# A change to a kernel

A Trainium2 kernel in Tile for eight cores. Each change is traced through the code before it is run; then its result is given, and at the end why.

## The inputs

From the reference program:

~~~python
D_MODEL = 1024
BATCH = 1
SEQ = 512
DEPTH = 1
DEC_BATCH = 1
DEC_SEQ = 256
PAST_LEN = 128
GRID_W = 64
EPS = 1e-6
POOL_WIDTH = D_MODEL // 2
POOL_WINDOWS = (2, 4, 8, 16)
POOL_GROUPS = len(POOL_WINDOWS)
POOL_GROUP_DIM = POOL_WIDTH // POOL_GROUPS
HEAD_DIM = 64
N_Q_HEADS = 8
N_KV_HEADS = 2
GQA_GROUP = N_Q_HEADS // N_KV_HEADS
ATTN_WIDTH = N_Q_HEADS * HEAD_DIM
KV_WIDTH = N_KV_HEADS * HEAD_DIM
MIX_WIDTH = POOL_WIDTH + ATTN_WIDTH
IN_WIDTH = POOL_WIDTH + ATTN_WIDTH + 2 * KV_WIDTH
ROPE_HALF = HEAD_DIM // 2
ROPE_THETA = 10000.0
ATTN_SCALE = 1.0 / math.sqrt(HEAD_DIM)
Q_BLOCK = 128
PEER_HEADS = 8
PEER_NKEYS = 128
PEER_EXPERTS = PEER_NKEYS * PEER_NKEYS
PEER_KEY_DIM = 256
PEER_HALF = PEER_KEY_DIM // 2
PEER_TOPK = 16
PEER_CHUNK = 128
kernel_name = "hymba_pool_gqa_peer_encoder"
_drawn_inputs = setup_float32
def setup_float32(seed: int = 0) -> dict:
    key = jax.random.key(0)
    ks = jax.random.split(key, 15)
    f32 = jnp.float32
    nrm = lambda k, shape, s: jax.random.normal(k, shape, f32) * s
    return {
        "x_prompt": nrm(ks[0], (BATCH, SEQ, D_MODEL), 1.0),
        "x_sample": nrm(ks[1], (DEC_BATCH, DEC_SEQ, D_MODEL), 1.0),
        "norm1_g": 1.0 + nrm(ks[2], (DEPTH, D_MODEL), 0.02),
        "w_in": nrm(ks[3], (DEPTH, D_MODEL, IN_WIDTH), D_MODEL ** -0.5),
        "pool_w": nrm(ks[4], (DEPTH, POOL_GROUPS, POOL_GROUP_DIM, POOL_GROUP_DIM), POOL_GROUP_DIM ** -0.5),
        "pool_scale": 1.0 + nrm(ks[5], (DEPTH, POOL_WIDTH), 0.02),
        "q_norm_g": 1.0 + nrm(ks[6], (DEPTH, HEAD_DIM), 0.02),
        "k_norm_g": 1.0 + nrm(ks[7], (DEPTH, HEAD_DIM), 0.02),
        "w_out": nrm(ks[8], (DEPTH, MIX_WIDTH, D_MODEL), MIX_WIDTH ** -0.5),
        "norm2_g": 1.0 + nrm(ks[9], (DEPTH, D_MODEL), 0.02),
        "peer_wq": nrm(ks[10], (DEPTH, D_MODEL, PEER_HEADS * PEER_KEY_DIM), D_MODEL ** -0.5),
        "peer_subkeys": nrm(ks[11], (DEPTH, PEER_HEADS, 2, PEER_NKEYS, PEER_HALF), PEER_HALF ** -0.5),
        "peer_u": nrm(ks[12], (DEPTH, PEER_EXPERTS, D_MODEL), D_MODEL ** -0.5),
        "peer_v": nrm(ks[13], (DEPTH, PEER_EXPERTS, D_MODEL), PEER_HEADS ** -0.5),
    }
def setup_float32(seed=0):
    import zlib
    import numpy as np
    out = dict(_drawn_inputs(seed))
    spreads = {}
    factors = {'norm1_g': 2.779, 'pool_scale': 8.216, 'q_norm_g': 8.0, 'k_norm_g': 8.0, 'norm2_g': 21.362}
    for name, (base, spread) in spreads.items():
        noise = np.random.default_rng([zlib.crc32(name.encode()), seed]).standard_normal(out[name].shape)
        drawn = base * np.exp(spread * noise) if base else spread * noise
        out[name] = __import__('jax').numpy.asarray(drawn.astype(out[name].dtype))
    for name, factor in factors.items():
        out[name] = (out[name] * factor).astype(out[name].dtype)
    return out
def setup_inputs():
    return {k: jnp.asarray(v).astype(jnp.bfloat16) for k, v in setup_float32(0).items()}
~~~

## The kernel

This version passes the check below. Parts that the changes do not touch are left out, as marked.

~~~python
import numpy as np
from concourse import mybir, bass
F32 = mybir.dt.float32
F16 = mybir.dt.float16
BF16 = mybir.dt.bfloat16
I32 = mybir.dt.int32
ALU = mybir.AluOpType
ACTF = mybir.ActivationFunctionType
AX = mybir.AxisListType
GROUPS = [list(range(8))]
NC = 8
PP, SS = 64, 32
T = PP + SS
EPS = 1e-6
WINDOWS = (2, 4, 8, 16)
STAIR = ((0, 1, 16), (1, 2, 8), (2, 4, 5), (4, 8, 3), (8, 16, 1))
NCAND = sum((a1 - a0) * n for a0, a1, n in STAIR)
def input_shard_spec():
    chip = ("core_a", "core_b", "hbm")
    return {
        "peer_wq": (None, None, chip),
        "peer_subkeys": (None, chip, None, None, None),
    }
SORD = np.concatenate([np.arange(0, SS, 2), np.arange(1, SS, 2)])
def rope_tables():
    inv = 1.0 / (10000.0 ** (np.arange(0, 32, 2, dtype=np.float32) / 32))
    tab = np.zeros((NC, T, 128), np.float32)
    for c in range(NC):
        pos = np.concatenate([PP * c + np.arange(PP), SS * c + SORD])
        row, col = (pos // 64).astype(np.float32), (pos % 64).astype(np.float32)
        ar, ac = row[:, None] * inv, col[:, None] * inv
        cos = np.concatenate([np.cos(ar), np.cos(ar), np.cos(ac), np.cos(ac)], 1)
        sin = np.concatenate([-np.sin(ar), np.sin(ar), -np.sin(ac), np.sin(ac)], 1)
        tab[c] = np.concatenate([cos, sin], 1)
    return tab
# ... lines 36 to 55 left out
def bc(ap, shape, axis):
    return ap.unsqueeze(axis).to_broadcast(shape)
def kernel(tc, ins, outs):
    nc = tc.nc
    v, s, g, pe, sp = nc.vector, nc.scalar, nc.gpsimd, nc.tensor, nc.sync
# ... lines 61 to 67 left out
    with ExitStack() as es:
# ... lines 69 to 72 left out
        pb = mixer_psum.enter_context(tc.psum_pool(name="psB", bufs=4))
        kvP_all = big.tile([128, 2, NC, PP], F16, name="kvP_all")
        kvS_all = big.tile([128, 2, NC, SS], F16, name="kvS_all")
        xnP_all = big.tile([128, NC, 8, PP], F16, name="xnP_all")
        xnS_all = big.tile([128, NC, 8, SS], F16, name="xnS_all")
        selP = big.tile([128, 3, PP], F16, name="selP")
        selS = big.tile([128, 3, SS], F16, name="selS")
        G_all = [big.tile([128, NC, 256], F16, name=f"G_all{j}") for j in range(4)]
        rcv = [big.tile([128, NC, 128], F16, name=f"rcv{j}") for j in range(4)]
        xnP_f, xnS_f = (t[:].rearrange("p r k t -> p (r k t)").bitcast(BF16) for t in (xnP_all, xnS_all))
        fin_all = [(xnP_f if j < 4 else xnS_f)[:, 1024 * (j % 4):1024 * (j % 4) + 1024].rearrange("p (r c) -> p r c", r=NC)
                   for j in range(6)]
        shared = [kvP_all, kvS_all, xnP_all, xnS_all, selP, selS] + G_all + rcv
        cc = es.enter_context(tc.collective(replica_groups=GROUPS, sems=6 + 16, shared_outs=[t[:] for t in shared]))
        es.enter_context(tc.manual_schedule())
        sems = iter(cc.sems)
        def send(dst_ap, src_ap, **pat):
            sem = next(sems)
            n = cc.remote_dma_broadcast_einops(dst_ap, src_ap, remote_sem=sem, **pat)
            return lambda: cc.wait_inc(sem, n, acquire=[dst_ap])
        r0 = es.enter_context(tc.sbuf_pool(name="route0", bufs=1))
        qT2 = [r0.tile([128, 2, n * NC], F16, name=f"qT2{n}") for n in (PP, SS)]
        skT = r0.tile([128, 2, 128], BF16, name="skT")
        iotai = r0.tile([128, 4, 128], I32, name="iotai")
        adiag = r0.tile([128, 4 * 8 * 32], BF16, name="adiag")
        wqt = big.tile([128, 8, 256], BF16, name="wqt")
        def head_q(psum, tag, dst, src, n, hfs=(0, 1)):
            for hf in hfs:
                ps = psum.tile([128, n], F32, name="qps", tag=tag)
                for k in range(8):
                    pe.matmul(ps[:], wqt[:, k, hf * 128:(hf + 1) * 128], src[:, :, k, :], start=k == 0, stop=k == 7)
                s.copy(dst[:, hf, :], ps[:])
        sE = r0.tile([128, 6, 2, 128], I32, name="sE")
        sv = r0.tile([128, 6, 2, 16], F32, name="sv")
        def top(psum, tag, tl, src):
            ps = psum.tile([128, 2, 2, 128], F32, name="sps", tag=tag)
            for jj, t in enumerate(tl):
                for hf in (0, 1):
                    pe.matmul(ps[:, jj, hf, :], src[:, hf, (t % 4) * 128:(t % 4) * 128 + 128], skT[:, hf, :], start=True, stop=True)
            v.scalar_tensor_tensor(sE[:, tl[0]:tl[0] + 2].rearrange("p a c b -> p (a c b)"),
                                   ps[:].bitcast(I32).rearrange("p a c b -> p (a c b)"), -128,
                                   iotai[:].rearrange("p a b -> p (a b)"), ALU.bitwise_and, ALU.bitwise_or)
            rows = [(sE[:, t, hf, :].bitcast(F32), sv[:, t, hf, :]) for t in tl for hf in (0, 1)]
            tmp = [r0.tile([128, 128], F32, name="tmp", tag="tmp", bufs=4) for _ in rows]
            for row, o in rows:
                v.max(out=o[:, 0:8], in_=row)
            for (row, o), t in zip(rows, tmp):
                v.match_replace(out=t[:], in_to_replace=o[:, 0:8], in_values=row, imm_value=-3.0e38)
            for (row, o), t in zip(rows, tmp):
                v.max(out=o[:, 8:16], in_=t[:])
        def route_a(t0, n):
            svn = sv[:, t0:t0 + n]
            svi = svn.bitcast(I32)
            c1 = r0.tile([128, n, 16], I32, name=f"c1{n}")
            c2 = r0.tile([128, n, 16], I32, name=f"c2{n}")
            v.tensor_scalar(c1[:], svi[:, :, 0, :], 127, 7, ALU.bitwise_and, ALU.logical_shift_left)
            v.tensor_scalar(c2[:], svi[:, :, 1, :], 127, None, ALU.bitwise_and)
            mx = r0.tile([128, n, 1], F32, name=f"mx{n}")
            v.tensor_scalar(mx[:], svn[:, :, 0, 0:1], 1.0 / 64, None, ALU.add)
            d1 = r0.tile([128, n, 16], F32, name=f"d1{n}")
            d2 = r0.tile([128, n, 16], F32, name=f"d2{n}")
            v.tensor_tensor(d1[:], svn[:, :, 0, :], mx[:].to_broadcast([128, n, 16]), ALU.subtract)
            v.tensor_tensor(d2[:], svn[:, :, 1, :], svn[:, :, 1, 0:1].to_broadcast([128, n, 16]), ALU.subtract)
            cand = r0.tile([128, n, NCAND], F32, name=f"cand{n}")
            code = r0.tile([128, n, NCAND], I32, name=f"code{n}")
            off = 0
            for a0, a1, nb in STAIR:
                na = a1 - a0
                shp = [128, n, na, nb]
                for dst, p1, p2, op in ((cand, d1, d2, ALU.add), (code, c1, c2, ALU.bitwise_or)):
                    v.tensor_tensor(dst[:, :, off:off + na * nb].rearrange("p h (a b) -> p h a b", a=na),
                                    p1[:, :, a0:a1].unsqueeze(3).to_broadcast(shp),
                                    p2[:, :, 0:nb].unsqueeze(2).to_broadcast(shp), op)
                off += na * nb
            v.scalar_tensor_tensor(cand[:].bitcast(I32).rearrange("p a b -> p (a b)"),
                                   cand[:].bitcast(I32).rearrange("p a b -> p (a b)"), -16384,
                                   code[:].rearrange("p a b -> p (a b)"), ALU.bitwise_and, ALU.bitwise_or)
            cv = r0.tile([128, n, 16], F32, name=f"cv{n}")
            rest = r0.tile([128, n, NCAND], F32, name=f"rest{n}")
            for h in range(n):
                v.max(out=cv[:, h, 0:8], in_=cand[:, h, :])
            for h in range(n):
                v.match_replace(out=rest[:, h, :], in_to_replace=cv[:, h, 0:8], in_values=cand[:, h, :], imm_value=-3.0e38)
            for h in range(n):
                v.max(out=cv[:, h, 8:16], in_=rest[:, h, :])
            cw = r0.tile([128, n, 16], F32, name=f"cw{n}")
            v.tensor_scalar(cw[:].bitcast(I32), cv[:].bitcast(I32), -16384, 8192, ALU.bitwise_and, ALU.bitwise_or)
            return cv, cw, n
        def route_b(cv, cw, n):
            th = r0.tile([128, n, 16], F32, name=f"th{n}")
            s.activation(th[:], cw[:], ACTF.Tanh, scale=0.5)
            cvi = cv[:].bitcast(I32)
            ii = r0.tile([128, 2, n, 16], I32, name=f"ii{n}")
            v.tensor_scalar(ii[:, 0], cvi, 7, 127, ALU.logical_shift_right, ALU.bitwise_and)
            v.tensor_scalar(ii[:, 1], cvi, 127, None, ALU.bitwise_and)
            sel_t = r0.tile([128, n, 3, 16], F16, name=f"sel_t{n}")
            v.tensor_copy(sel_t[:, :, 0:2, :].rearrange("p h i k -> p i h k"), ii[:])
            v.tensor_scalar(cw[:], th[:], -1.0, 1.0, ALU.mult, ALU.add)
            v.reciprocal(cw[:], cw[:])
            v.scalar_tensor_tensor(cw[:].rearrange("p a b -> p (a b)"), th[:].rearrange("p a b -> p (a b)"), 1.0,
                                   cw[:].rearrange("p a b -> p (a b)"), ALU.add, ALU.mult)
            zs = r0.tile([128, n, 1], F32, name=f"zs{n}")
            v.tensor_reduce(zs[:], cw[:], AX.X, ALU.add)
            v.reciprocal(zs[:], zs[:])
            v.tensor_tensor(sel_t[:, :, 2, :], cw[:], zs[:].to_broadcast([128, n, 16]), ALU.mult)
            return sel_t
        def route_c(psum, tag, sel_t, n, dst, eng):
            own_n = n * 128 // NC
            pts = psum.tile([48, n, 128], F16, name="pts", tag=tag)
            for i in range(n):
                pe.transpose(pts[:, i, :], sel_t[:, i].rearrange("p i k -> p (i k)"), id16)
            selT = r0.tile([48, NC, own_n], F16, name=f"selT{n}")
            (s.copy if eng is s else v.tensor_copy)(selT[:], pts[:].rearrange("p a (b t) -> p (a b) t", t=own_n))
            return send(dst[:], selT[:].rearrange("p s t -> p (s t)"), rearrange="R (i k) (S t) -> S (R k) i t", sizes={"i": 3})
        mixer = ExitStack()
        mp = mixer.enter_context(tc.sbuf_pool(name="mixer", bufs=1))
        s.preload_act_table_set("natural_log_exp_and_others")
        id16t = cp.tile([128, 128], F16, name="id16t")
        s.dma_start(out=id16t[:], in_=id16_d[:])
        id16 = id16t[:]
        wA = big.tile([128, 8, 1280], BF16, name="wA", tag="wA")
# ... lines 194 to 197 left out
        x = mp.tile([128, 1024], BF16, name="x")
        rope = mp.tile([T, 128], F32, name="rope")
        s.dma_start(out=rope[:], in_=rope_d[bass.ds(pid, 1), :, :].rearrange("o p f -> (o p) f"))
        xh = mp.tile([32, 1024], BF16, name="xh")
        grow = [cp.tile([8, 128], BF16, name=f"grow{i}") for i in range(3)]
        pid = pid_of_sp = sp.partition_id()
        sp.dma_start(out=x[0:PP, :], in_=xp[0, bass.ds(pid * PP, PP), :])
# ... lines 205 to 209 left out
        sp.dma_start(out=wA[:, 0:4, 0:512], in_=wi_r[:, 0:4, 0:512])
        pw = mp.tile([128, 4, 128], BF16, name="pw")
        sp.dma_start(out=pw[:], in_=pool_w[0].rearrange("g i o -> i g o"))
        qkg = cp.tile([T, 2, 64], BF16, name="qkg")
        def load_g(i, nm, n):
            g.dma_start(out=grow[i][0:n, :], in_=ins[nm][0, :].rearrange("(k p) -> k p", p=128))
# ... lines 216 to 224 left out
        band = mp.tile([128, 4, T], F16, name="band")
        g.dma_start(out=band[:], in_=band_d[bass.ds(pid_g, 1), :, :, :].rearrange("o p w f -> (o p) w f"))
        pid_sp = pid_of_sp
        def own(t, a0, n):
            r = t[0].rearrange("(c a p) d -> c p a d", c=NC, p=128)
            return r[bass.ds(pid_sp, 1), :, a0:a0 + n, :].rearrange("o p a d -> (o p) a d")
        uR = []
# ... lines 232 to 235 left out
        ux = [big.tile([128, 2, 1024], BF16, name="ux", tag="uraw", bufs=3) for _ in range(2)]
        uR += [t[:, i, :] for t in ux for i in range(2)]
        def load_u(eng, i):
            if i < 4:
                f = G_all[i][:].rearrange("p r f -> p (r f)").bitcast(BF16).rearrange("p (a d) -> p a d", a=2)
                eng.dma_start(out=f, in_=own(u, 2 * i, 2))
            elif i < 6:
                for a in (2 * i, 2 * i + 1):
                    eng.dma_start(out=uR[a].rearrange("p (a d) -> p a d", a=1), in_=own(u, a, 1))
            else:
                eng.dma_start(out=ux[i - 6][:], in_=own(u, 2 * i, 2))
        wB = big.tile([128, 8, 1024], BF16, name="wB", tag="wB")
        wo_r = w_out[0].rearrange("(k p) n -> p k n", p=128)
        skR = big.tile([128, 2, 128], BF16, name="skR")
        eps = cp.tile([128, 1], F32, name="eps")
        v.memset(eps[:], EPS)
        ln64 = cp.tile([128, 1], F32, name="ln64")
        v.memset(ln64[:], -4.1588830833596715)
        ones = cp.tile([128, 128], BF16, name="ones")
        v.memset(ones[:], 1.0)
        idb = cp.tile([128, 128], BF16, name="idb")
        idf = cp.tile([128, 128], F32, name="idf")
        iota8 = cp.tile([128, 128, 8], F16, name="iota8")
        uT = [big.tile([128, 8, 128], BF16, name=f"uT{a}") for a in range(16)]
        half = [0]
        def fill(eng, n=1):
            for _ in range(n):
                a, h = divmod(half[0], 2)
                if a == 16:
                    return
                pt = pb.tile([128, 4, 128], BF16, name="ptu", tag="b")
                for k in range(4):
                    pe.transpose(pt[:, k, :], uR[a][:, (4 * h + k) * 128:(4 * h + k + 1) * 128], idb[:])
                (s.copy if eng is s else v.tensor_copy)(uT[a][:, 4 * h:4 * h + 4], pt[:])
                half[0] += 1
        wsrc = mp.tile([128, 512], BF16, name="wsrc")
        v.memset(wsrc[:], 0.0)
        def warm(n):
            pt = pb.tile([128, 512], F32, name="warm", tag="b")
            for _ in range(n):
                pe.matmul(pt[:], wsrc[:, 0:128], wsrc[:], start=True, stop=True)
        warm(8)
        x1s = cp.tile([128, T, 8], F32, name="x1s")
        xnTP = cp.tile([128, 8, PP], F16, name="xnTP")
        xnTS = cp.tile([128, 8, SS], F16, name="xnTS")
        kvT = [cp.tile([128, 2, n], F16, name=f"kvT{n}") for n in (PP, SS)]
        with mixer:
            v.tensor_copy(idb[:], id16)
            v.tensor_copy(idf[:], id16)
            def modsum(n, nm):
                f = cp.tile([128, n], F32, name=nm + "f")
                v.tensor_reduce(f[:], id16.rearrange("p (r q) -> p q r", q=n), AX.X, ALU.add)
                h = cp.tile([128, n], F16, name=nm)
                v.tensor_copy(h[:], f[:])
                return h
# ... lines 291 to 293 left out
            def gain(i, n):
                pg = pb.tile([128, n], BF16, name="pg", tag="b")
                pe.transpose(pg[:], grow[i][0:n, :], idb[0:n, 0:n])
                gT = cp.tile([128, n], F32, name=f"gT{i}")
                v.tensor_copy(gT[:], pg[:])
                return gT[:]
            g1 = gain(0, 8)
            hT = []
            for i in (0, 1):
                xT = pb.tile([128, 4, T], F32, name="xT", tag="b")
                for k in range(4):
                    pe.matmul(xT[:, k, :], x[0:T, (4 * i + k) * 128:(4 * i + k + 1) * 128], id16[0:T, 0:T], start=True, stop=True)
                h = mp.tile([128, 4, 128], F16, name=f"hT{i}")
                v.tensor_tensor(h[:, :, 0:T], xT[:], bc(g1[:, 4 * i:4 * i + 4], [128, 4, T], 2), ALU.mult)
                hT.append(h)
            junk = mp.tile([128, 1024], BF16, name="junk")
            ss1 = mp.tile([T, 1], F32, name="ss1")
            s.activation(junk[0:T, :], x[0:T, :], ACTF.Square, accum_out=ss1[:])
            L1 = mp.tile([T, 1], F32, name="L1")
            s.activation(L1[:], ss1[:], ACTF.Ln, scale=1.0 / 1024, bias=eps[0:T, :])
            rsq = mp.tile([T, 1], F32, name="rsq")
            s.activation(rsq[:], L1[:], ACTF.Exp, scale=-1.0, bias=ln64[0:T, :])
            rs1 = mp.tile([T, 1], F32, name="rs1")
            s.activation(rs1[:], L1[:], ACTF.Exp, scale=-0.5)
            lrs = mp.tile([T, 1], F32, name="lrs")
            v.tensor_scalar(lrs[:], L1[:], -0.5, None, ALU.mult)
            tabs = [mp.tile([T, 2, 64], F32, name=f"tabs{i}") for i in (0, 1)]
            def make_tabs(i, sc):
                v.scalar_tensor_tensor(tabs[i][:, 0, :], rope[:, 0:64], sc, qkg[:, i, :], ALU.mult, ALU.mult)
                for b in (0, 1):
                    f = lambda ap, bb: ap.rearrange("p (c b f) -> p c b f", c=2, b=2)[:, :, bb, :]
                    v.scalar_tensor_tensor(f(tabs[i][:, 1, :], b), f(rope[:, 64:128], b), sc, f(qkg[:, i, :], 1 - b),
                                           ALU.mult, ALU.mult)
# ... lines 327 to 329 left out
            zK = pb.tile([T, 256], F32, name="zK", tag="b")
            for k in range(8):
                pe.matmul(zK[:], hT[k // 4][:, k % 4, 0:T], wA[:, k, 1024:1280], start=k == 0, stop=k == 7)
            def rope_parts(z, nh, ti, nm, between=None):
                t1 = mp.tile([T, nh, 64], F32, name="t1" + nm)
                t2 = mp.tile([T, nh, 64], F32, name="t2" + nm)
# ... lines 336 to 345 left out
            def head_scale(ss, nh, nm):
                rr = mp.tile([T, nh], F32, name="rr" + nm)
                s.activation(rr[:], ss, ACTF.Ln, scale=rsq[:], bias=eps[0:T, :])
                s.activation(rr[:], rr[:], ACTF.Exp, scale=-0.5, bias=lrs[:])
                return rr
            kv16 = mp.tile([T, 2, 128], F16, name="kv16")
            ssk = mp.tile([T, 2], F32, name="ssk")
# ... lines 353 to 358 left out
            zQ = [pb.tile([T, 256], F32, name=f"zQ{hh}", tag="b") for hh in (0, 1)]
            ptk = pb.tile([128, 2, T], F16, name="ptk", tag="b")
# ... lines 361 to 367 left out
            xhT = pb.tile([128, 8, 32], F32, name="xhT", tag="b")
            for k in range(8):
                pe.matmul(xhT[:, k, :], xh[:, k * 128:(k + 1) * 128], id16[0:32, 0:32], start=True, stop=True)
            v.tensor_copy(kvT[0][:], ptk[:, :, 0:PP])
            v.tensor_copy(kvT[1][:], ptk[:, :, PP:T])
            v.memset(wA[0:1, 4, 0:1], 0.0)
            v.memset(wB[0:1, 0, 0:1], 0.0)
            wait_kvP, wait_kvS = [send(dst[:], kt[:], repeat="R p c t -> S p c R t")
                                  for dst, kt in ((kvP_all, kvT[0]), (kvS_all, kvT[1]))]
            sp.dma_start(out=wA[:, 4:8, 0:512], in_=wi_r[:, 4:8, 0:512])
            for i in range(2):
                sp.dma_start(out=wB[:, 4 * i:4 * i + 4, :], in_=wo_r[:, 4 * i:4 * i + 4, :])
            sp.dma_start(out=wqt[:], in_=wq[0].rearrange("(k p) n -> p k n", p=128))
            sp.dma_start(out=skR[:], in_=sk[0, 0].rearrange("p k e -> k p e"))
            for i in range(3):
                load_u(sp, i)
            g.iota(iotai[:], pattern=[[0, 4], [1, 128]], base=0, channel_multiplier=0)
            g.iota(iota8[:], pattern=[[1, 128], [0, 8]], base=0, channel_multiplier=0, allow_small_or_imprecise_dtypes=True)
            qTp = [mp.tile([128, 2, PP], F16, name=f"qTp{hh}") for hh in (0, 1)]
            qTs = mp.tile([128, 4, SS], F16, name="qTs")
            for i in (0, 1):
                v.tensor_tensor(hT[i][:, :, T:128], xhT[:, 4 * i:4 * i + 4], bc(g1[:, 4 * i:4 * i + 4], [128, 4, 32], 2), ALU.mult)
            ssq = [mp.tile([T, 4], F32, name=f"ssq{hh}") for hh in (0, 1)]
            q16 = [mp.tile([T, 2, 2, 64], F16, name=f"q16{hh}") for hh in (0, 1)]
            sqq = [mp.tile([T, 4, 64], F32, name=f"sqq{hh}") for hh in (0, 1)]
            ssh = mp.tile([128, 1], F32, name="ssh")
            rs0 = mp.tile([128, 1], F32, name="rs0")
# ... lines 395 to 401 left out
            zP = pb.tile([128, 512], F32, name="zP", tag="b")
            def pooled(ks):
                for k in ks:
                    pe.matmul(zP[:], hT[k // 4][:, k % 4, :], wA[:, k, 0:512], start=k == 0, stop=k == 7)
            pooled(range(4))
            ptq = [None, None]
            for hh in (0, 1):
# ... lines 409 to 412 left out
                ptq[hh] = pb.tile([128, 2, T], F16, name="ptq", tag="b")
# ... lines 414 to 420 left out
            S = [None] * 6
            def score(j):
                for kv in (0, 1):
                    r = slice(kv * 64, kv * 64 + 64)
                    ps = pa.tile([128, 512], F32, name="sp2", tag=f"a{kv}")
                    pe.matmul(ps[:], qTp[j][r].rearrange("p h t -> p (h t)"),
                              kvP_all[r, 0].rearrange("p r t -> p (r t)"), start=True, stop=True)
                    S[2 * j + kv] = ps
            def score_S():
                for kv in (0, 1):
                    r = slice(kv * 64, kv * 64 + 64)
                    ps = pa.tile([128, 256], F32, name="sS", tag=f"a{kv}")
                    pe.matmul(ps[:], qTs[r].rearrange("p h t -> p (h t)"),
                              kvS_all[r, 0].rearrange("p r t -> p (r t)"), start=True, stop=True)
                    S[4 + kv] = ps
            def values(kv_all, nb):
                pt = pb.tile([128, nb, 128], F16, name="ptv", tag="b")
                m = 8 // nb
                for b in range(nb):
                    pe.transpose(pt[:, b, :], kv_all[:, 1, m * b:m * b + m, :].rearrange("p r t -> p (r t)"), id16)
                V = mp.tile([128, nb, 128], F16, name=f"V{nb}")
                s.copy(V[:], pt[:])
                return V
            nblk = [4, 4, 4, 4, 2, 2]
            p = [mp.tile([128, 128 * n], F16, name=f"p{i}") for i, n in enumerate(nblk)]
            PT = [mp.tile([128, n, 128], F16, name=f"PT{i}") for i, n in enumerate(nblk)]
            nm = [mp.tile([128, 1], F32, name=f"nm{i}") for i in range(6)]
            l = [mp.tile([128, 1], F32, name=f"l{i}") for i in range(6)]
            dg = [mp.tile([128, 128], F16, name=f"dg{i}") for i in range(6)]
            def vmax(i):
                v.tensor_reduce(nm[i][:], S[i][:], AX.X, ALU.max, negate=True)
            def exp(i):
                s.activation(p[i][:], S[i][:], ACTF.Exp, bias=nm[i][:], accum_out=l[i][:])
            def diag(i):
                v.reciprocal(l[i][:], l[i][:])
                v.tensor_scalar(dg[i][:], id16, l[i][:], None, ALU.mult)
            pps = [None] * 6
            def transp(i):
                pps[i] = pb.tile([128, nblk[i], 128], F32, name="ptp", tag="b")
                for b in range(nblk[i]):
                    pe.matmul(pps[i][:, b, :], p[i][:, b * 128:(b + 1) * 128], dg[i][:], start=True, stop=True)
            def evac(i, eng):
                (s.copy if eng is s else v.tensor_copy)(PT[i][:], pps[i][:])
            def residual(t, cols, db0):
                for d in range(t.shape[1]):
                    pe.matmul(t[:, d, :], x[0:T, (db0 + d) * 128:(db0 + d + 1) * 128], id16[0:T, cols], start=d == 0, stop=False)
                for d in range(t.shape[1]):
                    for k in range(4):
                        pe.matmul(t[:, d, :], wB[:, k, (db0 + d) * 128:(db0 + d + 1) * 128], mixP[:, k, cols], start=False, stop=False)
            def attend(t, mx, db0):
                n = t.shape[1]
                for d in range(n):
                    for k in range(4):
                        pe.matmul(t[:, d, :], wB[:, 4 + k, (db0 + d) * 128:(db0 + d + 1) * 128], mx[:, k, :],
                                  start=False, stop=k == 3 and d == n - 1)
            def norm2(t, cols, db0):
                n, c = t.shape[1], t.shape[2]
                sq = mp.tile([128, n, c], BF16, name=f"sq{c}{db0}")
                s.activation(sq[:], t[:], ACTF.Square)
                xg = mp.tile([128, n, c], F32, name=f"xg{c}{db0}")
                v.tensor_tensor(xg[:], t[:], bc(g2[:, db0:db0 + n], [128, n, c], 2), ALU.mult)
                return sq, xg
            def scale2(c, sqs):
                ss = pb.tile([128, c], F32, name="ss2", tag="b")
                sl = [sq[:, d, :] for sq in sqs for d in range(sq.shape[1])]
                for d in range(8):
                    pe.matmul(ss[:], ones[:], sl[d], start=d == 0, stop=d == 7)
                rs2 = mp.tile([128, c], F32, name=f"rs2{c}")
                s.activation(rs2[:], ss[:], ACTF.Ln, scale=1.0 / 1024, bias=eps[:])
                s.activation(rs2[:], rs2[:], ACTF.Exp, scale=-0.5)
                return rs2
            cS, cP = slice(PP, T), slice(0, PP)
            zp16 = mp.tile([128, 512], F16, name="zp16")
            dT = mp.tile([128, 4, T], F16, name="dT")
            mixP = mp.tile([128, 4, T], F16, name="mixP")
# ... lines 496 to 504 left out
            dps = pb.tile([128, 4, T], F32, name="dps", tag="b")
# ... lines 506 to 515 left out
            VP = values(kvP_all, 4)
# ... lines 517 to 519 left out
            yps = pb.tile([128, 4, T], F32, name="yps", tag="b")
# ... lines 521 to 529 left out
            x1P = [pa.tile([128, 4, PP], F32, name=f"x1P{i}", tag=f"a{i}") for i in (0, 1)]
# ... lines 531 to 533 left out
            opsP = pb.tile([128, 4, PP], F32, name="opsP", tag="b")
            for i, (j, kv) in enumerate(((0, 0), (0, 1), (1, 0), (1, 1))):
                for b in range(4):
                    for h in (0, 1):
                        pe.matmul(opsP[64 * h:64 * h + 64, 2 * kv + j, :], VP[:, b, 64 * kv:64 * kv + 64],
                                  PT[i][:, b, 64 * h:64 * h + 64], start=b == 0, stop=b == 3, tile_position=(0, 64 * h))
            mixA = mp.tile([128, 4, PP], F16, name="mixA")
            v.tensor_copy(mixA[:], opsP[:])
            residual(x1P[1], cP, 4)
            n2 = []
# ... lines 544 to 547 left out
            vmax(5)
            rs2P = scale2(PP, [n2[0][0], n2[1][0]])
            exp(4)
            exp(5)
            VS = values(kvS_all, 2)
            for i in (0, 1):
                v.tensor_tensor(xnTP[:, 4 * i:4 * i + 4, :], n2[i][1][:], bc(rs2P[:], [128, 4, PP], 1), ALU.mult)
            wait_P = send(xnP_all[:], xnTP[:], repeat="R p k t -> S p R k t")
            v.memset(uR[6][0:1, 0:1], 0.0)
            load_u(sp, 3)
            diag(4)
            diag(5)
            for i in (0, 1):
                v.tensor_copy(x1s[:, 0:PP, 4 * i:4 * i + 4].rearrange("p t b -> p b t"), x1P[i][:])
            transp(4)
            transp(5)
            evac(4, v)
            evac(5, s)
            opsS = pb.tile([128, 2, 2, SS], F32, name="opsS", tag="b")
            for kv in (0, 1):
                for b in range(2):
                    for h in (0, 1):
                        pe.matmul(opsS[64 * h:64 * h + 64, kv], VS[:, b, 64 * kv:64 * kv + 64],
                                  PT[4 + kv][:, b, :].rearrange("p (a h t) -> p h a t", a=2, h=2)[:, h],
                                  start=b == 0, stop=b == 1, tile_position=(0, 64 * h))
            mixS = mp.tile([128, 4, SS], F16, name="mixS")
            v.tensor_copy(mixS[:], opsS[:].rearrange("p k a t -> p (k a) t"))
            x1S = pa.tile([128, 8, SS], F32, name="x1S", tag="a1")
            residual(x1S, cS, 0)
            attend(x1S, mixS, 0)
            sqS, xgS = norm2(x1S, cS, 0)
            v.tensor_copy(x1s[:, PP:T, :].rearrange("p t b -> p b t"), x1S[:])
            rs2S = scale2(SS, [sqS])
            pts = pb.tile([128, 2, 128], BF16, name="skp", tag="b")
            for i in range(2):
                pe.transpose(pts[:, i, :], skR[:, i, :], idb[:])
            v.tensor_tensor(xnTS[:], xgS[:], bc(rs2S[:], [128, 8, SS], 1), ALU.mult)
            v.tensor_copy(skT[:], pts[:])
            wait_S = send(xnS_all[:], xnTS[:], repeat="R p k t -> S p R k t")
            s.preload_act_table_set("gelu_and_others")
        v.memset(uR[8][0:1, 0:1], 0.0)
        for i in range(4, 8):
            load_u(sp, i)
        vA = big.tile([128, 10, 1024], BF16, name="vA", tag="wA")
        vB = big.tile([128, 8, 1024], BF16, name="vB", tag="wB")
        def load_v(i):
            t, o, a0, n = ((vA, 0, 0, 5), (vA, 5, 5, 5), (vB, 0, 10, 3), (vB, 3, 13, 3))[i]
            v.memset(t[0:1, o, 0:1], 0.0)
            sp.dma_start(out=t[:, o:o + n, :], in_=own(vv, a0, n))
        def vblk(a):
            return vA[:, a, :] if a < 10 else vB[:, a - 10, :]
        mixer_psum.close()
        ph = es.enter_context(tc.psum_pool(name="psH", bufs=2))
        pc = es.enter_context(tc.psum_pool(name="psC", bufs=4))
        pb = es.enter_context(tc.psum_pool(name="psB2", bufs=2))
        rp = es.enter_context(tc.sbuf_pool(name="route", bufs=1))
        hidg = rp.tile([128, 16, 512], F16, name="hidg")
        NU, NV = 16, 12
        ug = [rp.tile([128, 1024], BF16, name=f"ug{i}")[:] for i in range(11)]
        ug += [kvP_all[:].rearrange("p c r t -> p (c r t)").bitcast(BF16), vB[:, 6, :], vB[:, 7, :],
               qT2[0][:].rearrange("p a t -> p (a t)").bitcast(BF16), iotai[:].rearrange("p a t -> p (a t)").bitcast(BF16)]
        vg = [None] * NV
        xnR = rp.tile([128, 1024], F16, name="xnR")
        eidx = rp.tile([128, SS], I32, name="eidx")
        h2 = [rp.tile([128, 2, 8], F32, name=f"h2{c}") for c in range(4)]
        hq = rp.tile([128, 8, 4], F32, name="hq")
        def rows_x():
            for h in (0, 1):
                ps = pc.tile([128, 512], F32, name="xrp", tag="c")
                for k in range(4):
                    for c in range(4):
                        pe.matmul(ps[32 * c:32 * c + 32, k * 128:(k + 1) * 128], xnTS[:, 4 * h + k, :], id16,
                                  start=k == 0, stop=k == 3, tile_position=(0, 32 * c))
                s.copy(xnR[:, h * 512:h * 512 + 512], ps[:])
        def tok(q, c):
            return 8 * c + q
        def gather(dst, table, t):
            g.indirect_dma_start(out=dst, out_offset=None, in_=table[0],
                                 in_offset=bass.IndirectOffsetOnAxis(ap=eidx[:, t:t + 1], axis=0))
        def gather_u(q):
            for c in range(4):
                gather(ug[(4 * q + c) % NU], u, tok(q, c))
        def gather_v(q):
            for c in range(4):
                i = (4 * q + c) % NV
                vg[i] = big.tile([128, 1024], BF16, name="vg", tag=f"uT{4 + i}")
                gather(vg[i][:], vv, tok(q, c))
        def quad_u(q, h):
            ps = [pc.tile([128, 512], F32, name="xbp", tag="c") for _ in range(4)]
            for c in range(4):
                r = slice(32 * c, 32 * c + 32)
                pe.matmul(ps[c][:], id32[r, tok(q, c):tok(q, c) + 1].to_broadcast([32, 128]), xnR[r, h * 512:h * 512 + 512],
                          start=True, stop=True, tile_position=(32 * c, 0))
            for c in range(4):
                row = ug[(4 * q + c) % NU][:, h * 512:h * 512 + 512]
                v.scalar_tensor_tensor(row, row, 1.0, ps[c][:],
                                       ALU.mult, ALU.mult, accum_out=h2[c][:, h, q:q + 1])
        def quad_a(q):
            for c in range(4):
                s.activation(hq[:, q, c:c + 1], h2[c][:, 0, q:q + 1], ACTF.Gelu, bias=h2[c][:, 1, q:q + 1])
        def quad_g(q):
            v.tensor_tensor(adiag[:, 33 * q:33 * q + 3 * 264 + 1:264], hq[:, q, :], selS[:, 2, q:32:8], ALU.mult)
        accV = []
        def quad_v(q):
            if not q:
                accV.extend(pb.tile([128, 512], F32, name="accV", tag="b") for _ in range(2))
            for h in (0, 1):
                for c in range(4):
                    pe.matmul(accV[h][32 * c:32 * c + 32, :], adiag[:, (8 * c + q) * 32:(8 * c + q) * 32 + 32],
                              vg[(4 * q + c) % NV][:, h * 512:h * 512 + 512], start=q == 0, stop=q == 7,
                              tile_position=(0, 32 * c))
        fill(s, 4)
        wait_P()
        head_q(pc, "c", qT2[0], xnP_all, 512)
        fill(s, 2)
        top(pc, "c", (0, 1), qT2[0])
        wait_S()
        head_q(pc, "c", qT2[1], xnS_all, 256)
        fill(s, 2)
        top(pc, "c", (4, 5), qT2[1])
        rows_x()
        rS = route_a(4, 2)
        x1hl = rp.tile([128, 2, 8, 48], F16, name="x1hl")
        gp = es.enter_context(tc.sbuf_pool(name="gates", bufs=2))
        x1g = cp.tile([128, 3, 128], F32, name="x1g")
        waits = [None] * 4
        def gate_batches():
            def prep(n):
                t0 = 8 * n
                oo = (r0, big)[n % 2].tile([128, 2, 128, 8], F16, name="oo", tag=("sE", "wqt")[n % 2])
                o1, o2 = oo[:, 0], oo[:, 1]
                shp = [128, 128, 8]
                v.tensor_tensor(o2, iota8[:], bc(selP[:, 1, t0:t0 + 8], shp, 1), ALU.is_equal)
                v.tensor_tensor(o1, iota8[:], bc(selP[:, 0, t0:t0 + 8], shp, 1), ALU.is_equal)
                v.tensor_tensor(o1, o1, bc(selP[:, 2, t0:t0 + 8], shp, 1), ALU.mult)
                return o1, o2
            nxt = prep(0)
            yield
            for n in range(8):
                o1, o2 = nxt
                if n % 2 == 0:
                    gs = big.tile([128, 128, 16], F16, name="gs", tag="uraw", bufs=3)
                for q in (0, 1):
                    if q == 0 and n < 7:
                        nxt = prep(n + 1)
                    ps = pb.tile([128, 4, 128], F32, name="gps", tag="b")
# ... lines 694 to 701 left out
        def sparse():
            for q in range(8):
                for h in (0, 1):
                    if q and not h:
                        quad_g(q - 1)
                    quad_u(q, h)
                    if h:
                        quad_a(q)
                        if q + NU // 4 < 8:
                            gather_u(q + NU // 4)
                    yield
        def product(j):
            waits[j]()
            at = big.tile([128, 16, NC, 16], F16, name="at", tag="uraw", bufs=3)
            hv = hidg[:].rearrange("p a (r t) -> p a r t", r=NC)[:, :, :, 16 * j:16 * j + 16]
            gv = G_all[j][:].rearrange("p r (a t) -> p a r t", a=16)
            part = lambda a0, a1: v.tensor_tensor(at[:, a0:a1], hv[:, a0:a1], gv[:, a0:a1], ALU.mult)
            if j:
                part(0, 16)
            return at if j else (at, part)
        spr = sparse()
        for a in range(16):
            for _ in range({6: 2, 8: 1, 10: 1, 12: 1, 14: 1}.get(a, 0)):
                next(spr)
            ps = ph.tile([128, 512], F32, name="hps", tag="h")
            for k in range(8):
                pe.matmul(ps[:], uT[a][:, k, :], xnP_all[:, :, k, :], start=k == 0, stop=k == 7)
                if k == 3:
                    fill(s, 2)
            s.activation(hidg[:, a, 0:512], ps[:], ACTF.Gelu)
            if a == 1:
                sel_S = route_b(*rS)
            if a == 2:
                wait_selS = route_c(pc, "c", sel_S, 2, selS, s)
                top(pc, "c", (2, 3), qT2[0])
                wait_selS()
# ... lines 738 to 741 left out
                rP = route_a(0, 4)
            if a == 6:
                gather_u(3)
            if a == 5:
                wait_selP = route_c(pc, "c", sel_P, 4, selP, v)
            elif a == 7:
                wait_selP()
                next(gb)
                load_v(1)
            elif a >= 8:
                next(gb, None)
                next(gb, None)
            if a in (8, 10):
                load_v(a // 2 - 2)
            fill(s, 2)
            if a == 4:
                sel_P = route_b(*rP)
            if a in (8, 12):
                gather_v(a // 4 - 2)
# ... lines 761 to 763 left out
            if a == 2:
                xv = x1s[:, 48:T, :].rearrange("p t k -> p k t")
                s.copy(x1hl[:, 0], xv)
                v.tensor_tensor(x1hl[:, 1], xv, x1hl[:, 0], ALU.subtract)
                ps = pb.tile([128, 3, 128], F32, name="xgp", tag="b")
# ... lines 769 to 771 left out
        def finish(j):
            rwaits[j]()
            sm = gp.tile([128, 128], F32, name="sm", tag="sm")
            v.tensor_reduce(sm[:], rcv[j][:].rearrange("p r c -> p c r"), AX.X, ALU.add)
            fin = gp.tile([128, 128], BF16, name="fin", tag="fin")
            v.tensor_tensor(fin[:], sm[:], x1g[:, j, :], ALU.add)
            return send(fin_all[j], fin[:], repeat="R p c -> S p R c")
        def store(j, w):
            w()
            o = outs[0][0].rearrange("(r m) (b c) -> m b r c", r=NC, b=8)[16 * j:16 * j + 16]
            sp.dma_start(out=o.rearrange("m b r c -> (m b) r c"), in_=fin_all[j])
        USTEP = [6 + 12 * i for i in range(10)]
        PSTEP, FSTEP = (19, 43, 79), (56, 91, 115)
        VSTEP = (12, 24, 36, 48, 60, 84, 108)
# ... lines 786 to 792 left out
        def residual_rows(n, t0, h):
            pf = pc.tile([n, 512], F32, name="pf", tag="c")
            for i in range(4):
                for e in (0, 1):
                    pe.matmul(pf[:, i * 128:(i + 1) * 128], x1hl[:, e, 4 * h + i, t0 - 48:t0 - 48 + n], id16, start=i == e == 0, stop=False)
            return pf
        def sample_out():
            vs, fl = ug[0].bitcast(F16), ug[1][0:SS, :]
            for h in (0, 1):
                c = slice(h * 512, h * 512 + 512)
                (v.tensor_copy if h else s.copy)(vs[:, c], accV[h][:])
            for h in (0, 1):
                c = slice(h * 512, h * 512 + 512)
                pf = pfS[h]
                pe.matmul(pf[:], id32[:], vs[:, c], start=False, stop=True)
                (v.tensor_copy if h else s.copy)(fl[:, c], pf[:])
            return [send(fin_all[4 + e].rearrange("p r c -> p (r c)"), fl[16 * e:16 * e + 16, :], repeat="R q c -> S (R q) c")
                    for e in (0, 1)]
        for j in range(4):
            stage = big.tile([128, 1024], F16, name="stage", tag=f"uT{j}")
            for h in (0, 1):
                ps = ph.tile([128, 512], F32, name="opsum", tag="h")
# ... lines 815 to 848 left out
        for h in (0, 1):
# ... lines 850 to 852 left out
            fl = gp.tile([16, 512], BF16, name="fl", tag="fl")
# ... lines 854 to 865 left out
~~~

## The check

Each version is built for the chip and then run in the instruction-level simulator with its race detector on. The run must end, and the outputs must be finite and agree with the reference within bounds. A version can fail by a data race, a semaphore race, a deadlock, NaN or inf, wrong values, a read of memory that it has not written, or a refusal by the build. The simulator fills memory that was never written with NaN and refuses most reads of bytes that still belong to an earlier tile. Tile gives a tile its slot at its first write; tiles of one tag take their slots in the order in which the code first writes them, while other ready work may be reordered; a deadlock over slots is found when the kernel is built.

## Change 1, to the kernel above

~~~diff
--- before.py
+++ after.py
@@ -91,24 +91,19 @@
             n = cc.remote_dma_broadcast_einops(dst_ap, src_ap, remote_sem=sem, **pat)
             return lambda: cc.wait_inc(sem, n, acquire=[dst_ap])
         r0 = es.enter_context(tc.sbuf_pool(name="route0", bufs=1))
-        qT2 = [r0.tile([128, 2, n * NC], F16, name=f"qT2{n}") for n in (PP, SS)]
+        wsk = r0.tile([128, 8, 256], F16, name="wsk")
         skT = r0.tile([128, 2, 128], BF16, name="skT")
         iotai = r0.tile([128, 4, 128], I32, name="iotai")
         adiag = r0.tile([128, 4 * 8 * 32], BF16, name="adiag")
         wqt = big.tile([128, 8, 256], BF16, name="wqt")
-        def head_q(psum, tag, dst, src, n, hfs=(0, 1)):
-            for hf in hfs:
-                ps = psum.tile([128, n], F32, name="qps", tag=tag)
-                for k in range(8):
-                    pe.matmul(ps[:], wqt[:, k, hf * 128:(hf + 1) * 128], src[:, :, k, :], start=k == 0, stop=k == 7)
-                s.copy(dst[:, hf, :], ps[:])
         sE = r0.tile([128, 6, 2, 128], I32, name="sE")
         sv = r0.tile([128, 6, 2, 16], F32, name="sv")
-        def top(psum, tag, tl, src):
+        def top(psum, tag, tl, src, m):
             ps = psum.tile([128, 2, 2, 128], F32, name="sps", tag=tag)
             for jj, t in enumerate(tl):
-                for hf in (0, 1):
-                    pe.matmul(ps[:, jj, hf, :], src[:, hf, (t % 4) * 128:(t % 4) * 128 + 128], skT[:, hf, :], start=True, stop=True)
+                r = m * (t % 4)
+                for k in range(8):
+                    pe.matmul(ps[:, jj].rearrange("p c b -> p (c b)"), src[:, r:r + m, k, :], wsk[:, k, :], start=k == 0, stop=k == 7)
             v.scalar_tensor_tensor(sE[:, tl[0]:tl[0] + 2].rearrange("p a c b -> p (a c b)"),
                                    ps[:].bitcast(I32).rearrange("p a c b -> p (a c b)"), -128,
                                    iotai[:].rearrange("p a b -> p (a b)"), ALU.bitwise_and, ALU.bitwise_or)
@@ -379,7 +374,7 @@
                 sp.dma_start(out=wB[:, 4 * i:4 * i + 4, :], in_=wo_r[:, 4 * i:4 * i + 4, :])
             sp.dma_start(out=wqt[:], in_=wq[0].rearrange("(k p) n -> p k n", p=128))
             sp.dma_start(out=skR[:], in_=sk[0, 0].rearrange("p k e -> k p e"))
-            for i in range(3):
+            for i in range(4):
                 load_u(sp, i)
             g.iota(iotai[:], pattern=[[0, 4], [1, 128]], base=0, channel_multiplier=0)
             g.iota(iota8[:], pattern=[[1, 128], [0, 8]], base=0, channel_multiplier=0, allow_small_or_imprecise_dtypes=True)
@@ -540,6 +535,23 @@
             mixA = mp.tile([128, 4, PP], F16, name="mixA")
             v.tensor_copy(mixA[:], opsP[:])
             residual(x1P[1], cP, 4)
+            pts = pb.tile([128, 2, 128], BF16, name="skp", tag="b")
+            for i in range(2):
+                pe.transpose(pts[:, i, :], skR[:, i, :], idb[:])
+            s.copy(skT[:], pts[:])
+            wqT = mp.tile([128, 4, 4, 128], BF16, name="wqT")
+            for i in range(4):
+                pt = pb.tile([128, 4, 128], BF16, name="wqp", tag="b")
+                for k in range(4):
+                    pe.transpose(pt[:, k, :], wqt[:, 4 * (i % 2) + k, (i // 2) * 128:(i // 2) * 128 + 128], idb[:])
+                (v.tensor_copy if i % 2 else s.copy)(wqT[:, i], pt[:])
+            def fold(i):
+                ps = pb.tile([128, 2, 2, 128], F32, name="wskp", tag="b")
+                for kk in (0, 1):
+                    for hf in (0, 1):
+                        k = 2 * i + kk
+                        pe.matmul(ps[:, kk, hf, :], wqT[:, 2 * hf + k // 4, k % 4, :], skT[:, hf, :], start=True, stop=True)
+                (v.tensor_copy if i % 2 else s.copy)(wsk[:, 2 * i:2 * i + 2], ps[:].rearrange("p k c b -> p k (c b)"))
             n2 = []
             for i in (0, 1):
                 attend(x1P[i], mixA, 4 * i)
@@ -549,20 +561,21 @@
             rs2P = scale2(PP, [n2[0][0], n2[1][0]])
             exp(4)
             exp(5)
+            fill(s, 1)
             VS = values(kvS_all, 2)
             for i in (0, 1):
                 v.tensor_tensor(xnTP[:, 4 * i:4 * i + 4, :], n2[i][1][:], bc(rs2P[:], [128, 4, PP], 1), ALU.mult)
             wait_P = send(xnP_all[:], xnTP[:], repeat="R p k t -> S p R k t")
-            v.memset(uR[6][0:1, 0:1], 0.0)
-            load_u(sp, 3)
             diag(4)
             diag(5)
             for i in (0, 1):
                 v.tensor_copy(x1s[:, 0:PP, 4 * i:4 * i + 4].rearrange("p t b -> p b t"), x1P[i][:])
             transp(4)
             transp(5)
+            fold(0)
             evac(4, v)
             evac(5, s)
+            fold(1)
             opsS = pb.tile([128, 2, 2, SS], F32, name="opsS", tag="b")
             for kv in (0, 1):
                 for b in range(2):
@@ -574,15 +587,14 @@
             v.tensor_copy(mixS[:], opsS[:].rearrange("p k a t -> p (k a) t"))
             x1S = pa.tile([128, 8, SS], F32, name="x1S", tag="a1")
             residual(x1S, cS, 0)
+            fill(s, 2)
             attend(x1S, mixS, 0)
+            fold(2)
+            fold(3)
             sqS, xgS = norm2(x1S, cS, 0)
             v.tensor_copy(x1s[:, PP:T, :].rearrange("p t b -> p b t"), x1S[:])
             rs2S = scale2(SS, [sqS])
-            pts = pb.tile([128, 2, 128], BF16, name="skp", tag="b")
-            for i in range(2):
-                pe.transpose(pts[:, i, :], skR[:, i, :], idb[:])
             v.tensor_tensor(xnTS[:], xgS[:], bc(rs2S[:], [128, 8, SS], 1), ALU.mult)
-            v.tensor_copy(skT[:], pts[:])
             wait_S = send(xnS_all[:], xnTS[:], repeat="R p k t -> S p R k t")
             s.preload_act_table_set("gelu_and_others")
         v.memset(uR[8][0:1, 0:1], 0.0)
@@ -605,7 +617,7 @@
         NU, NV = 16, 12
         ug = [rp.tile([128, 1024], BF16, name=f"ug{i}")[:] for i in range(11)]
         ug += [kvP_all[:].rearrange("p c r t -> p (c r t)").bitcast(BF16), vB[:, 6, :], vB[:, 7, :],
-               qT2[0][:].rearrange("p a t -> p (a t)").bitcast(BF16), iotai[:].rearrange("p a t -> p (a t)").bitcast(BF16)]
+               wsk[:, 0:4, :].rearrange("p a t -> p (a t)").bitcast(BF16), iotai[:].rearrange("p a t -> p (a t)").bitcast(BF16)]
         vg = [None] * NV
         xnR = rp.tile([128, 1024], F16, name="xnR")
         eidx = rp.tile([128, SS], I32, name="eidx")
@@ -658,15 +670,12 @@
                               tile_position=(0, 32 * c))
         fill(s, 4)
         wait_P()
-        head_q(pc, "c", qT2[0], xnP_all, 512)
+        top(pc, "c", (0, 1), xnP_all, 2)
         fill(s, 2)
-        top(pc, "c", (0, 1), qT2[0])
         wait_S()
-        head_q(pc, "c", qT2[1], xnS_all, 256)
-        fill(s, 2)
-        top(pc, "c", (4, 5), qT2[1])
-        rows_x()
+        top(pc, "c", (4, 5), xnS_all, 4)
         rS = route_a(4, 2)
+        top(pc, "c", (2, 3), xnP_all, 2)
         x1hl = rp.tile([128, 2, 8, 48], F16, name="x1hl")
         gp = es.enter_context(tc.sbuf_pool(name="gates", bufs=2))
         x1g = cp.tile([128, 3, 128], F32, name="x1g")
@@ -721,7 +730,7 @@
             return at if j else (at, part)
         spr = sparse()
         for a in range(16):
-            for _ in range({6: 2, 8: 1, 10: 1, 12: 1, 14: 1}.get(a, 0)):
+            for _ in range({5: 2, 8: 1, 10: 1, 12: 1, 14: 1}.get(a, 0)):
                 next(spr)
             ps = ph.tile([128, 512], F32, name="hps", tag="h")
             for k in range(8):
@@ -729,32 +738,33 @@
                 if k == 3:
                     fill(s, 2)
             s.activation(hidg[:, a, 0:512], ps[:], ACTF.Gelu)
+            if a == 0:
+                rows_x()
             if a == 1:
                 sel_S = route_b(*rS)
-            if a == 2:
                 wait_selS = route_c(pc, "c", sel_S, 2, selS, s)
-                top(pc, "c", (2, 3), qT2[0])
+                rP = route_a(0, 4)
+            if a == 3:
                 wait_selS()
                 v.scalar_tensor_tensor(eidx[:], selS[:, 0, :], 128.0, selS[:, 1, :], ALU.mult, ALU.add)
                 for q in range(3):
                     gather_u(q)
                 load_v(0)
-                rP = route_a(0, 4)
-            if a == 6:
+            if a == 5:
                 gather_u(3)
-            if a == 5:
+            if a == 4:
                 wait_selP = route_c(pc, "c", sel_P, 4, selP, v)
-            elif a == 7:
+            elif a == 6:
                 wait_selP()
                 next(gb)
                 load_v(1)
-            elif a >= 8:
+            elif a >= 7:
                 next(gb, None)
                 next(gb, None)
             if a in (8, 10):
                 load_v(a // 2 - 2)
             fill(s, 2)
-            if a == 4:
+            if a == 3:
                 sel_P = route_b(*rP)
             if a in (8, 12):
                 gather_v(a // 4 - 2)
~~~

### Trace

1. Hunks in order.
 - Route pool `r0`: `qT2` (2048 + 1024 B) goes and `wsk` (8·256·2 = 4096 B) comes. `head_q` goes. `top` multiplies `xnP_all`/`xnS_all` by `wsk`.
 - `load_u(sp, 3)` moves up, and the memset of `uR[6]` goes.
 - Mixer: skT transposes move up; `wqT` (4096 B, `mp`), four `wqp` and four `wskp` PSUM tiles of tag "b"; fills of 1 and 2.
 - `ug[14]` aliases `wsk[:, 0:4]`.
 - All `top` calls stand before the loop; `rows_x`, the route calls, gathers, `next(spr)` and gate steps change their `a`.

2. Algebra of `wsk`. `wqT[:, i]` takes `wqt[:, 4*(i%2)+k, (i//2)*128…]`, so i = 2·hf + block of four k. `fold` reads `wqT[:, 2*hf + k//4, k%4, :]`: k=0, hf=0 gives (0,0); k=5, hf=1 gives (3,1); k=7, hf=1 gives (3,3). Each is the transpose of wqt block k, half hf. lhsT is [e, d] and rhs is [e, key], so the output is [d, key], stored at `wsk[:, k, hf*128+key]`. All of k = 0..7 is written by folds 0..3.

3. `top` slices. For P, m=2: t=0,1,2,3 gives r=0,2,4,6, 2·64 = 128 tokens. For S, m=4: t=4,5 gives r=0,4, 4·32 = 128. This matches the old column order r·n + t. The output per jj is 256 fp32, and the two jj fill one 2 KiB bank. Does jj=1's start damage jj=0? The Trainium skill's PSUM page says start clears bits, not data, and jj=0 has already reached `stop=k == 7`. Closed.

4. Precision. Rounding moves from f16 q to f16 wsk (typical size near 0.03, well in range). The relative error is of the same 2^-11 order, summed in fp32, so scores keep about the old noise. The low 7 bits are overwritten by `iotai` as before. No visible cause of wrong values.

5. Operands. bf16 transposes write bf16 PSUM tiles in unit-step, even runs; each `wqp` is 1 KiB and each `wskp` 2 KiB, one bank. The four groups of `wskp` are each start and stop, so none accumulates. Evacuations are on ScalarE and VectorE only. `skT` is written by `s.copy(skT[:], pts[:])` before fold 0, and `wqT` before every fold; `skR` and `wqt` are loaded before `iotai`'s iota. Closed.

6. Do four "b" slots cycle into a deadlock? Around the critical stretch: ptu (s), ptv (s), ptp4, ptp5, wskp0 (s), then evac(4) on v and evac(5) on s. ScalarE order is exp 4, exp 5, fill, V, fold 0, evac 5. When wskp0 needs a slot, at most ptv, ptp4 and ptp5 hold the others, and the evacuations of ptv and ptp4 wait for no later PE instruction. After it, wskp1 (v), opsS (v by mixS), fills (s), wskp2/3, ss2: each drains through code already written. The open groups in x1P and x1S sit in other banks (pool `pa`), so the interleaved PE work clears none of their bits.

7. Do the new mixer fills read an unloaded `uR`? Hidden earlier fills are possible, but in the passing version only `uR[0..5]` were loaded before `load_u(sp, 3)`, so they are at most 12 halves. Adding 1 and 2 gives 15, under the 16 halves covered by the four loads. The removed memset touched one element that the load overwrote whole; the dependency it forced protects no data. Closed.

8. Peers write `G_all` by remote sends while it holds u rows; is every local read over? A peer's gates need selP from every core. The send of selP stands at a=4. Visible fills before it: 1+2+4+2 = 9, 4·4 = 16 in a=0..3, and 2 at k==3 of a=4, total 27. `G_all` needs 16 halves and even `uR[11]` needs 24. The transposes of route_c follow on PE, whose matmuls complete in program order by the TensorE page, then copy, then send. Closed for the printed lines; gate_batches is partly left out.

9. `uT[a]` readiness: before a=0 there are 9 halves, so `uT[0]` is full; each trip adds 4 and consumes 2. All 32 are reached by a=5. The gs tiles of tag "uraw" start at a=7, after the last ux read.

10. Aliases. `gather_u(3)` at a=5 writes ug[12..15]: vB rows 6 and 7, `wsk`, `iotai`. The last reader of the latter two is `top(…(2, 3)…)` before the loop. `wsk[:, 0:4]` is 1024 elements, the row size. wB's last reader is `attend(x1S…)`. The "wqt" slot is free after the wqp transposes, "sE" after top(2,3), and prep(0) first writes at a=6. Closed.

11. Names through the loop. `rS` exists before a=1; `rP` is set at a=1 and used at a=3; `sel_P` at 3, used at 4; wait_selP at 6. eidx and gathers 0..2 come at a=3, `rows_x` at a=0, and quad_u(0) at a=5 needs both. The spr total stays 6 steps. The extra gate steps use `next(gb, None)`. The number and order of sends per core is unchanged, so the semaphore iterator is not exhausted.

12. Space in bytes, late phase. big: 127040; cp printed: about 11232; r0 now about 27296; rp 43008; gp 3584. The sum is 212160 against about 208 KiB (212992), so at most about 832 B remain for unprinted tiles such as other small identities. Mixer phase: printed `mp` is about 48544 with wqT if the Q rope temporaries are separate per hh, and about 46496 if they share a name. The first gives 214112, over by 1120 or more; the second 212064, inside. The first figure reserves r0's late route tiles and x1g during the mixer, which first write only later. rope_parts' calls are left out, so this does not settle.

13. Weighing. Order, aliases, slots and algebra close. The riskiest new access is the gather into `wsk`'s bytes, closed by top(2,3) standing before the loop. The one open matter is SBUF space, where a refusal by the build is possible but not shown. The forecast is a pass, with a refusal as the main alternative.

Verdict before the run: it passes the check (chance of passing: 70 in 100).

### Result

The version was refused by the build.

~~~text
AssertionError: matmul: the stationary operand (lhsT) lowers to [[4096, 128], [512, 2], [1, 64]], which must be a [K, M] pattern with exactly one free dimension (got 3 dims including the partition dim); slice or rearrange lhsT so its free dims merge (the compiler back end: "RHS AP can only have one free dimension")
~~~

## Trying a fix

The message refuses a stationary operand with two free dims, [512, 2] and [1, 64]. It is `src[:, r:r + m, k, :]` in the changed `top`, first reached from `top(pc, "c", (0, 1), xnP_all, 2)`. `xnP_all` is [128, NC, 8, PP], so a row holds 4096 elements and the next r lies 8·64 = 512 on, while one k names only 64 adjacent tokens: the dims cannot merge. `xnS_all` has the same slip, with step 256, count 4. The deleted `head_q` used such a slice only as the moving operand. The repair must give each matmul one r as lhsT and put its tokens in their own output partitions. Column tiles do this as `opsP` and `rows_x` already do; changing the layout of `xnP_all` would also alter its send and its other readers.

~~~diff
--- before.py
+++ after.py
@@ -104,5 +104,8 @@
                 r = m * (t % 4)
                 for k in range(8):
-                    pe.matmul(ps[:, jj].rearrange("p c b -> p (c b)"), src[:, r:r + m, k, :], wsk[:, k, :], start=k == 0, stop=k == 7)
+                    for c in range(m):
+                        w = 128 // m
+                        pe.matmul(ps[w * c:w * c + w, jj].rearrange("p c b -> p (c b)"), src[:, r + c, k, :], wsk[:, k, :],
+                                  start=k == 0, stop=k == 7, tile_position=(0, w * c))
             v.scalar_tensor_tensor(sE[:, tl[0]:tl[0] + 2].rearrange("p a c b -> p (a c b)"),
                                    ps[:].bitcast(I32).rearrange("p a c b -> p (a c b)"), -128,
~~~

Each lhsT is now [128, 64] or [128, 32] with step 1, and the outputs start at multiples of 64 or 32, so the token order r·n + t is kept. The interleaved groups occupy different quadrants; a start for jj=1 meets only finished groups of jj=0. No buffer or semaphore is added. The build stopped while tracing `top`, so the SBUF total, with perhaps 832 B or less to spare, may still be refused, as may later reordered steps. Chance of passing: 73 in 100.

The patched version was refused by the build.

~~~text
ValueError: Not enough space for pool "mixer" with 47.40625 kb per partition, max_allocated=0 in MemoryType.SB. There was 46.0625 kb per partition left
Pool allocated at kernel.py:186
~~~

### A second try, on top of the first

The first fault is gone: `top` is no longer refused, and a space fault behind it now shows. The pool "mixer" asks for 47.40625 KiB, or 48544 B, a partition and 46.0625 KiB, or 47168 B, are left: 1376 B too few. 48544 is trace step 12's larger `mp` total. The change added 4096 B there with `wqT = mp.tile([128, 4, 4, 128], ...)`, and 1024 B net in `r0`, where `wsk` replaced `qT2`. `wsk` must outlive the mixer, but `wqT` is dead after `fold(3)`. The repair must give its 4096 B bytes that are idle until then. `sE` in `r0` has 6144 B, and its first write comes in `top`, after the mixer. A view of `sE[:, 0:4]` holds 1024 words, exactly 2048 bf16, and keeps every fold.

~~~diff
--- before.py
+++ after.py
@@ -543,5 +543,5 @@
                 pe.transpose(pts[:, i, :], skR[:, i, :], idb[:])
             s.copy(skT[:], pts[:])
-            wqT = mp.tile([128, 4, 4, 128], BF16, name="wqT")
+            wqT = sE[:, 0:4].rearrange("p a c b -> p (a c b)").bitcast(BF16).rearrange("p (i k e) -> p i k e", i=4, k=4)
             for i in range(4):
                 pt = pb.tile([128, 4, 128], BF16, name="wqp", tag="b")
~~~

The mixer falls to 44448 B, 2720 B inside the room. Overlapping accesses of one tile are ordered, so `top` writes `sE` after the folds have read it, and `top` writes each row before reading it. Each lhsT stays a run of 128. The late pools are the main risk: the printed `rp` and `gp` need 46592 of 47168 B, leaving 576 B for unprinted tiles. After that, only the moved steps' order remains untested. Chance of passing: 77 in 100.

The patched version passed the check.

The run confirms both repairs together in the simulator; neither hunk was proven alone, and the patched version was not run on a chip. The patch cures the faults for the check. It gives up one wide matmul per k for two or four narrow ones; `wqT` could also be a tile of tag "sE", as `oo` is. The second try's "only the moved steps' order remains untested" is false: the folded scores' values were untested too. Its claim that the first write of `sE` comes in `top` rests also on left-out mixer lines, which are not printed. The first try's "832 B or less to spare" took only the late phase's figure from step 12; the mixer phase was the one over the limit. The "must" of both tries is too strong: copying the tokens of one `top` tile into adjacent elements would also merge the free dims, and freeing any 1376 B in the mixer phase would also have removed the second refusal.

## Why change 1 failed

The rule that decides the first fault comes from the message: a stationary operand is [K, M] with one free dimension. Before the change `wqt` and `qT2` gave it single runs.

The second rule is that of space. Pools open together must fit the 208 KiB a partition that the Trainium skill's SBUF page leaves usable, and `r0` and `cp` count whole even where tiles are first written later. The smaller `r0` and `mp` fitted before.

On a chip. The build refuses this version, so no program exists and nothing reaches a chip.

The trace in hindsight. Step 3 computed the slices ("m=2: t=0,1,2,3 gives r=0,2,4,6, 2·64 = 128 tokens") and checked the count of 128, the column order and the output bank, but not the form of the weight pattern. Step 5, "Operands ... Closed", looked at the transposes, the evacuations and the writers of `skT` and `wqT`, and never at the lhsT of the `top` matmul. The diff shows this access moving from the moving to the stationary place.

Step 12 left SBUF space open and was right to: its first figure, 214112, over by 1120, foretold the second refusal. The run's shortfall is 256 B larger, likely in part unprinted tiles. It bears out the larger `mp` total and the reservation of late tiles during the mixer, the two points left unsettled. Step 13 called space "the one open matter", which was false, since the lhsT form was open too; and 70 in 100 was high beside a printed figure over the limit.

To carry over. When a change gives a matmul a new stationary operand, as when a tensor moves there from the moving place, write out its [step, count] pairs and check that the free dimensions merge into one; a correct column count is not enough. Where a space sum straddles the limit, put short-lived tiles in bytes that are idle at that time.
